# A change to a kernel

A Trainium2 kernel in raw Bass. Each change is traced through the code before it is run; then its result is given, and at the end why.

## The inputs

From the reference program:

~~~python
D_MODEL = 2048
BATCH = 1
SEQ = 256
DEPTH = 1
N_META = 16
EPS = 1e-6
HG_HEADS = 8
HG_KDIM = 128
HG_VDIM = 128
HG_WIDTH_K = HG_HEADS * HG_KDIM
HG_WIDTH_V = HG_HEADS * HG_VDIM
HG_CHUNK = 64
AT_HEADS = 8
AT_HDIM = 128
AT_WIDTH = AT_HEADS * AT_HDIM
IDX_HEADS = 16
IDX_HDIM = 64
IDX_TOPK_MAX = 256
Q_BLOCK = 128
D_FF = 5632
CONV_W = 3
IN_SIZES = (HG_WIDTH_K, HG_WIDTH_K, HG_WIDTH_V, HG_WIDTH_V,
            AT_WIDTH, AT_WIDTH, AT_WIDTH,
            IDX_HEADS * IDX_HDIM, IDX_HDIM, IDX_HEADS,
            D_MODEL, D_MODEL)
D_IN = sum(IN_SIZES)
kernel_name = "hgrn2_dsa_gated_hybrid_block"
_drawn_inputs = setup_inputs
def setup_inputs(seed: int = 0) -> dict:
    key = jax.random.key(seed)
    ks = jax.random.split(key, 20)
    nrm = jax.random.normal
    f32 = jnp.float32
    def gain(k, shape):
        return 1.0 + 0.02 * nrm(k, shape, f32)
    return {
        "x": nrm(ks[0], (BATCH, SEQ, D_MODEL), f32),
        "meta_tokens": nrm(ks[1], (N_META, D_MODEL), f32),
        "attn_norm_w": gain(ks[2], (DEPTH, D_MODEL)),
        "w_in": nrm(ks[3], (DEPTH, D_MODEL, D_IN), f32) * D_MODEL ** -0.5,
        "hgrn_lb_logits": 0.5 * nrm(ks[4], (DEPTH + 1, HG_WIDTH_K), f32),
        "hgrn_norm_w": gain(ks[5], (DEPTH, HG_VDIM)),
        "idx_k_norm_w": gain(ks[6], (DEPTH, IDX_HDIM)),
        "w_branch_hgrn": nrm(ks[7], (DEPTH, HG_WIDTH_V, D_MODEL), f32) * HG_WIDTH_V ** -0.5,
        "w_branch_dsa": nrm(ks[8], (DEPTH, AT_WIDTH, D_MODEL), f32) * AT_WIDTH ** -0.5,
        "w_out": nrm(ks[9], (DEPTH, D_MODEL, D_MODEL), f32) * D_MODEL ** -0.5,
        "ffn_norm_w": gain(ks[10], (DEPTH, D_MODEL)),
        "w_ffn_gate": nrm(ks[11], (DEPTH, D_MODEL, D_FF), f32) * D_MODEL ** -0.5,
        "w_ffn_up": nrm(ks[12], (DEPTH, D_MODEL, D_FF), f32) * D_MODEL ** -0.5,
        "ffn_conv_w": nrm(ks[13], (DEPTH, CONV_W, D_FF), f32) * CONV_W ** -0.5,
        "ffn_conv_b": 0.01 * nrm(ks[14], (DEPTH, D_FF), f32),
        "w_ffn_down": nrm(ks[15], (DEPTH, D_FF, D_MODEL), f32) * D_FF ** -0.5,
        "final_norm_w": gain(ks[16], (D_MODEL,)),
    }
def setup_inputs(seed=0):
    import zlib
    import numpy as np
    out = dict(_drawn_inputs(seed))
    spreads = {}
    factors = {'attn_norm_w': 2.87,
     'hgrn_lb_logits': 2.773,
     'hgrn_norm_w': 6.902,
     'idx_k_norm_w': 3.861,
     'ffn_norm_w': 3.937,
     'ffn_conv_b': 28.5,
     'final_norm_w': 8.42}
    for name, (base, spread) in spreads.items():
        noise = np.random.default_rng([zlib.crc32(name.encode()), seed]).standard_normal(out[name].shape)
        drawn = base * np.exp(spread * noise) if base else spread * noise
        out[name] = __import__('jax').numpy.asarray(drawn.astype(out[name].dtype))
    for name, factor in factors.items():
        out[name] = (out[name] * factor).astype(out[name].dtype)
    return out
~~~

## The kernel

This version passes the check below. Parts that the changes do not touch are left out, as marked.

~~~python
from contextlib import ExitStack
import concourse.bass as bass
from concourse import mybir
F32 = mybir.dt.float32
F32R = mybir.dt.float32r
ACT = mybir.ActivationFunctionType
ALU = mybir.AluOpType
AX = mybir.AxisListType
ds = bass.ds
P = 128
D = 2048
KT = D // P
META, SEQ = 16, 256
T = META + SEQ
T0 = META - 2
TQ = T - T0
HEADS = 8
FF = 5632
FT = FF // P
FH = FT // 2
CH = 16
NC = T // CH
IDXH = 16
TOPK = 64
EPS = 1e-6
SCALE = float(P) ** -0.5
BIG = 2.0 ** 100
FUTURE = -2.0 ** 126
TAKEN = -2.0 ** 127
U_IQ = 0
U_KI = U_IQ + 8
U_QFI = U_KI + 2
U_GATE = U_QFI + 24
U_ATT = U_GATE + 32
U_G = U_ATT + 24
U_MERGE = U_G + 8
U_OUT = U_MERGE + 16
U_FF = U_OUT + 16
U_DOWN = U_FF + 2 * FH
U_FF2 = U_DOWN + FH
U_DOWN2 = U_FF2 + 2 * FH
U_END = U_DOWN2 + FH
C_HQ, C_HG, C_AQ, C_IQ, C_IK, C_IW, C_GA, C_GB = 0, 3072, 4096, 7168, 8192, 8256, 8272, 10320
V_ATTN, V_FFN, V_LB0, V_LB1, V_HGN, V_IDXK, V_CB = 0, 16, 32, 40, 48, 49, 50
V_A = 94
V_C0, V_C1, V_B = 0, 44, 88
V_C2, V_FIN, V_C = 0, 44, 60
ZB = HEADS * T * 4
class Steps:
    def __init__(self, sem):
        self.sem, self.base, self.per, self.i, self.j = sem, 0, 0, None, 0
    def enter(self, i, per):
        self.base, self.i, self.per, self.j = self.base + self.j, i, per, 0
    def leave(self, times):
        assert self.j == self.per, (self.j, self.per)
        self.base, self.i, self.j = self.base + self.per * times, None, 0
    def value(self):
        return self.base + self.j if self.i is None else self.i * self.per + (self.base + self.j)
    def link(self, eng, ins):
        ins.then_inc(self.sem, 1)
        self.j += 1
        eng.wait_ge(self.sem, self.value())
def hybrid_block(nc, x, meta_tokens, attn_norm_w, w_in, hgrn_lb_logits, hgrn_norm_w, idx_k_norm_w,
# ... lines 64 to 66 left out
    with ctx:
        SLAB = 212832
        ctx.enter_context(nc.sbuf_tensor("slab", [P, SLAB // 4], F32))
        ORIGIN = 16512
        def at(name, offset, shape, dt=F32):
            size = 4
            for n in shape[1:]:
                size *= n
            assert offset + size <= SLAB, (name, offset + size)
            return nc.alloc_sbuf_tensor_at(name, shape, dt, offset=ORIGIN + offset, align_bytes=8)
# ... lines 77 to 81 left out
        UA = 98304
        u_hi = at("u_hi", UA, [P, KT, T], F32R)
        u_lo = at("u_lo", UA + 17408, [P, KT, T], F32R)
        m_hi = at("m_hi", UA, [P, KT, TQ], F32R)
        m_lo = at("m_lo", UA + 17408, [P, KT, TQ], F32R)
        R = [133120 + ZB * j for j in range(9)]
        BIAS = R[8]
        STG = BIAS + 2304
        CON = STG + 4112
        x_tok = [at(f"x_tok{i}", R[0] + 8192 * i, [P, D]) for i in range(3)]
        junk = at("junk", R[0] + 24576, [P, D])
        vec_rows = at("vec_rows", R[7], [P, 3, P])
        z_qf = at("z_qf", R[0], [P, 2 * HEADS, T])
        z_q, z_k = z_qf[:, 0:HEADS, :], z_qf[:, HEADS:2 * HEADS, :]
        z_v = at("z_v", R[2], [P, HEADS, T])
        band = at("band", R[3], [CH, HEADS, T])
        z_b = at("z_b", R[4], [P, HEADS, T])
        sig = at("sig", R[5], [P, HEADS, T])
        iq = at("iq", R[6], [P, 8, TQ])
        k_raw = at("k_raw", R[5], [P, T])
        k_sq = at("k_sq", R[5] + 1088, [P, T])
        k_rs = at("k_rs", R[5] + 2176, [P, T])
        iw_raw = at("iw_raw", R[5] + 3264, [P, TQ])
        relu = [[at(f"relu{a}{t}", R[7] + 1088 * (2 * a + t), [P, T]) for t in range(2)] for a in range(2)]
        score = [at(f"score{t}", R[7] + 4352 + 1088 * t, [P, T]) for t in range(2)]
        top8 = at("top8", R[7] + 6528, [P, 8])
        ki = at("ki", R[7] + 6592, [P, T])
        diff = [at(f"diff{a}", R[5] + 2176 * a, [P, 2 * NC, CH]) for a in range(2)]
        pairs = [at(f"pairs{a}", R[5] + 4352 + 2176 * a, [P, 2 * NC, CH]) for a in range(2)]
        z_att = at("z_att", R[4], [P, 24, T])
        state = at("state", R[7], [P, HEADS, P])
        k_tok = at("k_tok", R[7] + 4096, [CH, 4, P])
        v_tok = at("v_tok", R[7] + 6144, [CH, 4, P])
        iq_st = [at(f"iq_st{a}", STG + 1024 * a, [P, SEQ]) for a in range(2)]
        gate_st = [at(f"gate_st{a}", STG + 1032 * a, [P, TQ]) for a in range(2)]
        k_st = [at(f"k_st{a}", STG + 2048 * a, [P, HEADS, CH]) for a in range(2)]
        v_st = [at(f"v_st{a}", STG + 2048 * a + 512, [P, HEADS, CH]) for a in range(2)]
        q_st = [at(f"q_st{a}", STG + 2048 * a + 1024, [P, HEADS, CH]) for a in range(2)]
        a_st = [at(f"a_st{a}", STG + 2048 * a + 1536, [CH, HEADS, CH]) for a in range(2)]
        qkv_st = at("qkv_st", STG, [P, 3, T])
        probs = at("probs", R[7], [P, 2, T])
        v_keys = at("v_keys", R[7] + 2176, [P, 3, P])
        p_keys = at("p_keys", R[7] + 3712, [P, 2, SEQ])
        p_meta = at("p_meta", R[7] + 5760, [CH, TQ])
        probs2 = at("probs2", R[7] + 6792, [2, CH])
        stat = at("stat", R[7] + 6880, [P, 12])
        ya_hi = at("ya_hi", R[4], [P, HEADS, TQ], F32R)
        ya_lo = at("ya_lo", R[5], [P, HEADS, TQ], F32R)
        z_g = at("z_g", R[3], [P, HEADS, TQ])
        o_sq = at("o_sq", R[0], [P, HEADS, TQ])
        o_rs = at("o_rs", R[1], [P, HEADS, TQ])
# ... lines 133 to 149 left out
        ident = at("ident", CON, [P, P])
# ... lines 151 to 162 left out
        ps = [ctx.enter_context(nc.psum_tensor(f"ps{i}", [P, 512], F32)) for i in range(8)]
        gate_spill = nc.dram_tensor("gate_spill", (P, 2 * KT, TQ), F32).ap()
        def sem(name):
            return ctx.enter_context(nc.semaphore(name))
# ... lines 167 to 205 left out
        scanned = sem("scanned")
        diff_ready = sem("diff_ready")
        decay_ready = sem("decay_ready")
        pair_ready = sem("pair_ready")
        band_used = sem("band_used")
        band_taken = sem("band_taken")
        prep_e = sem("prep_e")
        prep_d = sem("prep_d")
        prep_x = sem("prep_x")
        prep_done = sem("prep_done")
        spill_copied = sem("spill_copied")
        spilled = [sem("spilled0"), sem("spilled1")]
        staged = sem("staged")
        turned = sem("turned")
        tok_copied = sem("tok_copied")
        step_done = sem("step_done")
        state_ready = sem("state_ready")
        qkv_staged = sem("qkv_staged")
        v_turned = sem("v_turned")
        logits = sem("logits")
        v_copied = sem("v_copied")
        max_ready = sem("max_ready")
        exp_done = sem("exp_done")
        p_ready = sem("p_ready")
        p_turned = sem("p_turned")
# ... lines 231 to 279 left out
        N_PANELS = U_END // 2
# ... lines 281 to 283 left out
        def _(sp):
# ... lines 285 to 296 left out
            for half in range(2):
                sp.dma_start(vec_rows[V_IDXK:V_IDXK + 1, 0, 64 * half:64 * half + 64],
                             idx_k_norm_w).then_inc(vec_in, 16)
            def load(p, slot, source, guarded=True):
                if guarded:
                    sp.wait_ge(lo_ready, 2 * p - 2)
                sp.dma_start(raw[slot][:], source).then_inc(landed[slot], 16)
            def columns(first, count, source, c0):
                with sp.Fori(0, count // 2) as i:
                    for b in range(2):
                        load(2 * i + (first + b), (first + b) % 2, source[:, :, ds(512 * i + (c0 + 256 * b), 256)])
# ... lines 308 to 326 left out
            for half, (u_ff, u_down) in enumerate(((U_FF, U_DOWN), (U_FF2, U_DOWN2))):
                with sp.Fori(0, FH // 2) as i:
                    for b, src in ((0, wg_cols), (1, wu_cols)):
                        load(2 * i + (u_ff // 2 + b), (u_ff // 2 + b) % 2,
                             src[:, :, ds(256 * i + half * FH * P, 256)])
                def down(p, slot, row):
                    sp.wait_ge(lo_ready, 2 * p - 2)
                    sp.dma_start(raw_d[slot], wd_rows[:, row, :]).then_inc(landed[slot], 16)
                first = u_down // 2
                down(first, first % 2, slice(half * FH, half * FH + 2))
# ... lines 337 to 344 left out
        def _(pool):
            steps = Steps(pool_step)
            for tile in (ident, bias2, onehot):
                pool.memset(tile[:], 0.0).then_inc(pool_step, 1)
            pool.memset(ones[:], 1.0).then_inc(consts, 1)
            pool.memset(keep[:], 1.0).then_inc(pool_step, 1)
# ... lines 351 to 365 left out
                    pool.tensor_copy(iq_st[j][:], iq[:, ds(2 * i + j, 1), 2:TQ].rearrange("p a t -> p (a t)"))\
                        .then_inc(iq_staged, 1)
            pool.wait_ge(score_added, IDXH + 2)
            for t in range(2):
                pool.affine_select(out=score[t][:], in_=score[t][:], compare_op=ALU.is_ge, fill=FUTURE,
                                   base=META + P * t, pattern=[[-1, T]], channel_multiplier=1)\
                    .then_inc(score_masked, 1)
            for t in range(2):
                pool.wait_ge(chosen, t + 1)
                pool.affine_select(out=bias[:, t, :], in_=bias[:, t, :], compare_op=ALU.is_ge, fill=-BIG,
                                   base=META + P * t, pattern=[[-1, T]], channel_multiplier=1)\
                    .then_inc(bias_ready, 1)
            pool.wait_ge(prep_done, 4)
            pool.wait_ge(band_taken, 5)
            pool.wait_ge(spilled[0], 16 * 16)
            pool.wait_ge(spilled[1], 16 * 16)
            def stage(c, slot):
                tok = ds(c * CH, CH)
                pool.tensor_copy(k_st[slot][:], z_k[:, :, tok]).then_inc(staged, 1)
                pool.tensor_copy(v_st[slot][:], z_v[:, :, tok]).then_inc(staged, 1)
                pool.tensor_copy(q_st[slot][:], z_q[:, :, tok]).then_inc(staged, 1)
                pool.tensor_copy(a_st[slot][:], band[:, :, tok]).then_inc(staged, 1)
            for c in range(2):
                stage(c, c)
            with pool.Fori(1, 8) as i:
                for b in range(2):
                    pool.wait_ge(step_done, 4 * i + (2 * b - 2))
                    stage(2 * i + b, b)
            pool.wait_ge(step_done, 2 * (NC - 1) - 2)
            stage(NC - 1, (NC - 1) % 2)
            def stage_head(h):
                for n in range(3):
                    pool.tensor_copy(qkv_st[:, n, :], z_att[:, ds(h + 8 * n, 1), :].rearrange("p a t -> p (a t)"))\
                        .then_inc(qkv_staged, 1)
            pool.wait_ge(step_done, 2 * NC)
            pool.wait_ge(z_free, U_G - 32 + 2)
            stage_head(0)
            with pool.Fori(1, 8) as h:
                pool.wait_ge(logits, h)
                stage_head(h)
            def gate_pair(n, slot):
                pool.dma_start(gates[slot][:], gate_spill[:, :, :].rearrange("p (g k) t -> p g k t", g=2)
                               [:, :, n, :]).then_inc(gate_in[slot], 16)
            pool.wait_ge(qkv_staged, 3 * HEADS)
            for n in range(4):
                gate_pair(n, n)
            with pool.Fori(1, 4) as i:
                for a in range(4):
                    pool.wait_ge(m_ready, 4 * i + (a - 3))
                    pool.dma_start(gates[a][:], gate_spill[:, :, :].rearrange("p (g k) t -> p g k t", g=2)
                                   [:, :, ds(4 * i + a, 1), :].rearrange("p g k t -> p g (k t)"))\
                        .then_inc(gate_in[a], 16)
            def x_panel(slot, cols):
                pool.dma_start(x_st[slot][:, 1:3, :], x_rows[:, :, cols]).then_inc(x_st_in[slot], 16)
                pool.dma_start(x_st[slot][0:META, 0, :], meta_tokens[:, cols]).then_inc(x_st_in[slot], 16)
            def squares(n, tile, last=False):
                pool.wait_ge(out_free, n + 3)
                src = h_res[:, tile, :].rearrange("p a t -> p (a t)")
                steps.link(pool, pool.tensor_tensor(h_sq[:], src, src, ALU.mult))
                ins = pool.tensor_tensor(ssq[:], ssq[:], h_sq[:], ALU.add)
                if last:
                    ins.then_inc(ssq_ready, 1)
                else:
                    steps.link(pool, ins)
# ... lines 430 to 444 left out
        def _(pe):
            mm = nc.tensor.matmul
            def products(acc, s, ks, mov_hi, mov_lo, wk=None, first=0, last=KT - 1):
                for k in ks:
                    mm(acc, w_hi[s][:, k, :], mov_hi(k), start=(k == first), stop=False)
                    mm(acc, w_hi[s][:, k, :], mov_lo(k), start=False, stop=False)
                    ins = mm(acc, w_lo[s][:, k, :], mov_hi(k), start=False, stop=(k == last))
                return ins
            def tokens(t0, hi=u_hi, lo=u_lo, end=T):
                return lambda k: hi[:, k, t0:end], lambda k: lo[:, k, t0:end]
            def project(n, s, bank, t0, parts=((0, KT),), between=()):
                pe.wait_ge(lo_ready, n + 1)
                for q, (a, b) in enumerate(parts):
                    ins = products(ps[bank][:, 0:T - t0], s, range(a, b), *tokens(t0))
                    if q == len(parts) - 1:
                        ins.then_inc(projected, 1)
                    if q < len(between):
                        between[q]()
# ... lines 463 to 468 left out
            for k in range(KT):
# ... lines 470 to 476 left out
                ins.then_inc(x_turned, 1)
            pe.wait_ge(ul_ready, KT)
            with pe.Fori(0, 2) as i:
                for u in range(4):
# ... lines 481 to 486 left out
            pe.wait_ge(key_sq, 1)
            mm(ps[2][:, 0:T], ones[:], k_sq[:], start=True, stop=True).then_inc(key_sum, 1)
            pe.wait_ge(z_free, 12)
            for t in range(2):
# ... lines 491 to 512 left out
            with pe.Fori(0, 4) as i:
                for u in range(8):
                    n = U_GATE + u
                    pe.wait_ge(gates_free, 8 * i + (u + 1))
                    project(8 * i + n, n % 4, n % 2, T0)
                    if u == 0:
                        pe.wait_ge(band_taken, i + 1)
                    for s in (2 * u, 2 * u + 1):
                        pe.wait_ge(pair_ready, 16 * i + (s + 1))
                        for a in range(2):
                            o = ps[2 + a][0:CH, 0:T].rearrange("p (c t) -> p c t", t=CH)[:, :, s:CH]
                            r = pairs[s % 2][:, NC * a:NC * a + NC, s:CH]
                            ins = mm(o, onehot[:, 15 - s:31 - s], r, start=(s == 0), stop=(s == CH - 1))
                        ins.then_inc(band_used, 1)
            def turn(k, slot, h0, wait_stage):
                pe.wait_ge(staged, wait_stage)
                for j in range(4):
                    nc.tensor.transpose(ps[2][0:CH, P * j:P * j + P], k_st[slot][:, h0 + j, :], ident[:])
                for j in range(4):
                    ins = nc.tensor.transpose(ps[3][0:CH, P * j:P * j + P], v_st[slot][:, h0 + j, :], ident[:])
                ins.then_inc(turned, 1)
            def step(k, slot, h0, update=True):
                pe.wait_ge(tok_copied, 2 * k + 2)
                pe.wait_ge(state_ready, k + 2)
                for j in range(4):
                    mm(ps[5][:, CH * j:CH * j + CH], state[:, h0 + j, :], q_st[slot][:, h0 + j, :],
                       start=(j == 0), stop=False, skip_group_check=True)
                for j in range(4):
                    ins = mm(ps[5][:, CH * j:CH * j + CH], v_tok[:, j, :], a_st[slot][:, h0 + j, :],
                             start=False, stop=True, skip_group_check=True)
                if update:
                    for j in range(4):
                        ins = mm(ps[4][:, P * j:P * j + P], k_tok[:, j, :], v_tok[:, j, :], start=True, stop=True)
                ins.then_inc(step_done, 1)
            pe.wait_ge(gates_free, 32 + 2)
            with pe.Fori(0, 2) as i:
                k = 0
                for u in range(12):
                    n = U_ATT + u
                    pe.wait_ge(z_free, 12 * i + (n - 32 + 1))
                    def half(k):
                        c = k // 2
                        return 16 * i + k, c % 2, 4 * (k % 2), 32 * i + 4 * (c + 1)
                    kk, slot, h0, st = half(k)
                    turn(kk, slot, h0, st)
                    if u % 3 == 0:
                        k2, slot2, h02, st2 = half(k + 1)
                        def mid(a=(kk, slot, h0), b=(k2, slot2, h02, st2)):
                            step(*a)
                            turn(*b)
                        project(12 * i + n, n % 4, n % 2, 0, ((0, 8), (8, KT)),
                                (mid, lambda b=(k2, slot2, h02): step(*b)))
                        k += 2
                    else:
                        project(12 * i + n, n % 4, n % 2, 0, ((0, 8), (8, KT)),
                                (lambda a=(kk, slot, h0): step(*a),))
                        k += 1
            for k in (32, 33):
                turn(k, 0, 4 * (k % 2), 4 * NC)
                step(k, 0, 4 * (k % 2), False)
            pe.wait_ge(o_sq_ready, 2)
            for h in range(HEADS):
                if h >= 6:
                    pe.wait_ge(o_std, h - 5)
                mm(ps[2 + h % 6][:, 0:TQ], ones[:], o_sq[:, h, :], start=True, stop=True).then_inc(o_sum, 1)
            pe.wait_ge(o_std, HEADS)
            with pe.Fori(0, 2) as i:
                for u in range(4):
                    pe.wait_ge(qkv_staged, 12 * i + 3 * (u + 1))
                    for m, (a, b) in enumerate(((0, META), (META, META + P), (META + P, T))):
                        ins = nc.tensor.transpose(ps[6][0:b - a, P * m:P * m + P], qkv_st[:, 2, a:b], ident[:])
                    ins.then_inc(v_turned, 1)
                    for t in range(2):
                        mm(ps[4 + t][:, 0:T], qkv_st[:, 0, META + P * t:META + P * t + P], qkv_st[:, 1, :],
                           start=True, stop=True)
                    mm(ps[4][0:2, T:T + CH], qkv_st[:, 0, T0:META], qkv_st[:, 1, 0:CH],
                       start=True, stop=True).then_inc(logits, 1)
                    def turn_p(i=i, u=u):
                        pe.wait_ge(p_ready, 4 * i + (u + 1))
                        pe.wait_ge(v_copied, 8 * i + 2 * (u + 1))
                        for t in range(2):
                            nc.tensor.transpose(ps[7][0:CH, 2 + P * t:2 + P * t + P], probs[:, t, 0:META], ident[:])
                            for m in range(2):
                                nc.tensor.transpose(ps[6][:, SEQ * m + P * t:SEQ * m + P * t + P],
                                                    probs[:, t, META + P * m:META + P * m + P], ident[:])
                        nc.tensor.transpose(ps[7][0:CH, 0:2], probs2[:], ident[0:2, 0:2]).then_inc(p_turned, 1)
                    def values(i=i, u=u):
                        pe.wait_ge(p_copied, 8 * i + 2 * (u + 1))
                        pe.wait_ge(ya_ready, 4 * i + (u + 1))
                        mm(ps[2][:, 0:TQ], v_keys[0:CH, 0, :], p_meta[:], start=True, stop=False)
                        mm(ps[2][:, 2:TQ], v_keys[:, 1, :], p_keys[:, 0, :], start=False, stop=False)
                        mm(ps[2][:, 2:TQ], v_keys[:, 2, :], p_keys[:, 1, :], start=False, stop=True)\
                            .then_inc(pv_done, 1)
# ... lines 606 to 626 left out
            with pe.Fori(0, 4) as i:
                for u in range(4):
# ... lines 629 to 636 left out
                    nc.tensor.transpose(ps[bank][:, 0:META], x_st[u // 2][0:META, 0, P * (u % 2):P * (u % 2) + P],
                                        ident[0:META, 0:META]).then_inc(xt_turned, 1)
                    pe.wait_ge(lo_ready, 4 * i + (n + 1))
                    products(ps[u % 2][:, 0:TQ], n % 4, range(KT), lambda k: m_hi[:, k, :], lambda k: m_lo[:, k, :])\
                        .then_inc(projected, 1)
            pe.wait_ge(ssq_ready, 1)
            mm(ps[4][:, 0:TQ], ones[:], ssq[:], start=True, stop=True).then_inc(ssq_sum, 1)
            for half, (u_ff, u_down) in enumerate(((U_FF, U_DOWN), (U_FF2, U_DOWN2))):
                if half == 0:
# ... lines 646 to 648 left out
                with pe.Fori(0, FH // 2) as i:
                    for u in range(4):
# ... lines 651 to 658 left out
                        ins.then_inc(projected, 1)
                def down(n, s, u, tile, half=half):
                    pe.wait_ge(lo_ready, n + 1)
                    first = isinstance(tile, int) and tile == 0
# ... lines 663 to 704 left out
        def _(act):
            activation = nc.scalar.activation
            def settle():
                act.wait_ge(consts, 6)
            def round_unit(n, m, landed_at):
                if m > 3:
                    act.wait_ge(projected, n - 3)
                if m % 2 == 0:
                    act.wait_ge(landed[(m // 2) % 2], landed_at)
                activation(w_hi[m % 4][:], raw[(m // 2) % 2][:, :, P * (m % 2):P * (m % 2) + P], ACT.Copy)\
                    .then_inc(hi_ready, 1)
            def ahead(n):
                if n + 3 < U_END:
                    round_unit(n + 3, n + 3, landed_by[(n + 3) // 2])
            def pace(n0, per, times):
                out = []
                for u in range(per):
                    units = [n0 + 3 + u + per * t for t in range(times)]
                    if units[-1] >= U_END:
                        return None
                    at = [landed_by[m // 2] for m in units]
                    grows = {b - a for a, b in zip(at, at[1:])}
                    if len(grows) > 1:
                        return None
                    out.append(grows.pop())
                return out
            def loop(n0, per, times, body, early=0):
                full = times
                while full > 1 and pace(n0 + early, per, full) is None:
                    full -= 1
                if full > 1:
                    grows = pace(n0 + early, per, full)
                    with act.Fori(0, full) as i:
                        for u in range(per):
                            m = n0 + early + u + 3
                            body(i, u, lambda m=m, g=grows[u]: round_unit(per * i + m, m, g * i + landed_by[m // 2]))
                for i in range(full if full > 1 else 0, times):
                    for u in range(per):
                        body(i, u, lambda n=n0 + early + per * i + u: ahead(n))
            act.wait_ge(consts, 6)
            activation(spare[:, 0:1], eps[:], ACT.Copy).then_inc(gates_free, 2)
            activation(spare[:, 1:2], eps[:], ACT.Copy).then_inc(relu_done, 4)
            act.wait_ge(z_free, 2)
            act.wait_ge(x_in, 48)
# ... lines 749 to 770 left out
            ahead(9)
            def score_unit(i, u, split):
                act.wait_ge(scored, 4 * i + (u + 1))
                act.wait_ge(score_added, 4 * i + (u + 1))
                for t in range(2):
                    activation(relu[u % 2][t][:], ps[2 + 2 * (u % 2) + t][:, 0:T], ACT.Relu).then_inc(relu_done, 1)
                split()
            loop(U_QFI, 4, 4, score_unit)
            for u in range(8):
                n = U_QFI + 16 + u
                ahead(n)
                if u == 1:
                    act.wait_ge(z_free, U_QFI + 16 + 2)
                    activation(sig[:], z_k[:], ACT.Sigmoid).then_inc(sig_ready, 1)
                    act.wait_ge(sig_ready, 1)
                    activation(z_k[:], z_k[:], ACT.Sigmoid, scale=-1.0).then_inc(sig_ready, 1)
                if u == 2:
                    activation(z_q[:], z_q[:], ACT.Silu).then_inc(sig_ready, 1)
# ... lines 789 to 791 left out
            def decays(i, u):
                for s in (2 * u, 2 * u + 1):
                    act.wait_ge(diff_ready, 16 * i + (s + 1))
                    activation(diff[s % 2][:, :, s:CH], diff[s % 2][:, :, s:CH], ACT.Exp).then_inc(decay_ready, 1)
            def gate_unit(i, u, split):
                if u == 0:
                    decays(i, 0)
# ... lines 799 to 804 left out
                act.wait_ge(projected, 8 * i + (U_GATE + u + 1))
                activation(gate_st[b][:], ps[(U_GATE + u) % 2][:, 0:TQ], ACT.Copy).then_inc(gates_free, 1)
                act.wait_ge(gates_free, 8 * i + (u + 3))
                act.dma_start(gate_spill[:, ds(8 * i + u, 1), :].rearrange("p a t -> p (a t)"), gate_st[b][:])\
                    .then_inc(spilled[b], 16)
                if u == 7:
                    act.wait_ge(pair_ready, 16 * i + 16)
                    settle()
                    zb = z_b[:].rearrange("p h t -> p (h t)")[:, ds(2 * T * i, 2 * T)]
                    activation(diff[0][:].rearrange("p c t -> p (c t)"), zb, ACT.Exp).then_inc(prep_e, 1)
                    act.wait_ge(prep_d, i + 1)
                    dec = decay[:].rearrange("p h c -> p (h c)")[:, ds(2 * NC * i, 2 * NC)]
                    activation(dec, dec, ACT.Exp).then_inc(prep_x, 1)
                    activation(diff[1][:].rearrange("p c t -> p (c t)"), zb, ACT.Exp).then_inc(prep_x, 1)
                    for q in range(2):
                        act.wait_ge(spilled[q], 64 * i + 64)
            loop(U_GATE, 8, 4, gate_unit)
            def copy_tok(k):
                act.wait_ge(turned, k + 1)
                activation(k_tok[:].rearrange("p a b -> p (a b)"), ps[2][0:CH, :], ACT.Copy).then_inc(tok_copied, 1)
                activation(v_tok[:].rearrange("p a b -> p (a b)"), ps[3][0:CH, :], ACT.Copy).then_inc(tok_copied, 1)
            def att_unit(i, u, split):
                k = 4 * (u // 3) + (0, 2, 3)[u % 3]
                copy_tok(16 * i + k)
                split()
                if u % 3 == 0:
                    copy_tok(16 * i + (k + 1))
            loop(U_ATT, 12, 2, att_unit)
            act.wait_ge(staged, 4 * NC)
            act.wait_ge(state_ready, 2 * (NC - 1) + 2)
            edge = T - CH
            copy_tok(32)
            activation(o_sq[:, :, 0:edge - T0], z_v[:, :, T0:edge], ACT.Square).then_inc(o_sq_ready, 1)
            copy_tok(33)
            act.wait_ge(state_ready, 2 * NC + 2)
            activation(o_sq[:, :, edge - T0:TQ], z_v[:, :, edge:T], ACT.Square).then_inc(o_sq_ready, 1)
            for h in range(HEADS):
                act.wait_ge(o_sum, h + 1)
                activation(o_rs[:, h, :], ps[2 + h % 6][:, 0:TQ], ACT.Sqrt, bias=eps[:], scale=1.0 / P)\
                    .then_inc(o_std, 1)
            def head_unit(i, u, split):
                h1 = 4 * i + (u + 1)
                act.wait_ge(v_turned, h1)
                activation(v_keys[0:CH, 0, :], ps[6][0:CH, 0:P], ACT.Copy).then_inc(v_copied, 1)
                activation(v_keys[:, 1:3, :], ps[6][:, P:3 * P].rearrange("p (a b) -> p a b", a=2), ACT.Copy)\
                    .then_inc(v_copied, 1)
# ... lines 851 to 857 left out
                act.wait_ge(p_turned, h1)
                activation(p_keys[:].rearrange("p a b -> p (a b)"), ps[6][:], ACT.Copy).then_inc(p_copied, 1)
                activation(p_meta[:], ps[7][0:CH, 0:TQ], ACT.Copy).then_inc(p_copied, 1)
                act.wait_ge(pv_done, h1)
                settle()
# ... lines 863 to 866 left out
            for h in range(HEADS + 1):
                if h < HEADS:
                    activation(z_g[:, h, :], z_g[:, h, :], ACT.Silu).then_inc(g_ready, 1)
                if h:
                    act.wait_ge(o_gated, h)
                    activation(yh_hi[:, h - 1, :], z_v[:, h - 1, T0:T], ACT.Copy).then_inc(yh_hi_ready, 1)
            def merge_unit(i, u, split):
                act.wait_ge(gate_in[u], 16 * i + 16)
                activation(gates[u][:], gates[u][:], ACT.Sigmoid).then_inc(gate_sig, 1)
                split()
                act.wait_ge(m_sum, 4 * i + (u + 1))
                settle()
                activation(m_hi[:, ds(4 * i + u, 1), :].rearrange("p a t -> p (a t)"), gates[u][:, 0, :], ACT.Copy)\
                    .then_inc(mh_ready, 1)
            ahead(U_MERGE)
            loop(U_MERGE, 4, 4, merge_unit, early=1)
            def out_unit(i, u, split):
                act.wait_ge(xt_turned, 4 * i + (u + 1))
                settle()
                activation(h_res[:, ds(4 * i + u, 1), :].rearrange("p a t -> p (a t)"), ps[2 + u % 2][:, T0:T],
                           ACT.Copy).then_inc(xt_ready, 1)
                split()
            loop(U_OUT, 4, 4, out_unit, early=1)
# ... lines 890 to 897 left out
            for half, (u_ff, u_down) in enumerate(((U_FF, U_DOWN), (U_FF2, U_DOWN2))):
                def ff_unit(i, u, split, half=half):
                    split()
                    if u < 2:
                        act.wait_ge(ff_taken, 4 * i + (2 * FH * half + u + 5))
                        activation(conv[u][:], conv[u][:], ACT.Silu).then_inc(silu_ready, 1)
                    else:
                        a = u - 2
                        act.wait_ge(ff_taken, 4 * i + (2 * FH * half + u + 5))
                        settle()
                        activation(hid_hi[:, ds(2 * i + a, 1), :].rearrange("p a t -> p (a t)"), conv[a][:], ACT.Copy)\
                            .then_inc(hidh_ready, 1)
# ... lines 910 to 922 left out
            for t in range(2):
                for j in range(4):
                    act.wait_ge(f_turned, 4 * t + j + 1)
                    activation(out_tok[:, t, 512 * j:512 * j + 512], ps[4 * t + j][:], ACT.Copy).then_inc(f_copied, 1)
        @block.vector
        def _(dve):
# ... lines 929 to 931 left out
            def rest(n, m):
                dve.wait_ge(hi_ready, n + 1)
                v.tensor_tensor(w_lo[m % 4][:], raw[(m // 2) % 2][:, :, P * (m % 2):P * (m % 2) + P],
                                w_hi[m % 4][:].bitcast(F32), ALU.subtract).then_inc(lo_ready, 1)
            def ahead(n, m):
                if isinstance(n, int) and n + 3 >= U_END:
                    return
                rest(n + 3, m + 3)
# ... lines 940 to 1002 left out
            def top_keys(t, rounds):
                for r in range(rounds):
                    link(v.max(top8[:], score[t][:]))
                    link(v.match_replace(score[t][:], top8[:], score[t][:], TAKEN))
            for u in range(8):
# ... lines 1008 to 1010 left out
                if u < 4:
                    top_keys(u // 2, 4)
                    if u % 2:
                        t = u // 2
                        link(v.tensor_scalar(bias[:, t, :], score[t][:], TAKEN, BIG, ALU.is_equal, ALU.mult))
                        v.tensor_scalar(bias[:, t, :], bias[:, t, :], -BIG, None, ALU.add).then_inc(chosen, 1)
                if u == 4:
                    dve.wait_ge(sig_ready, 2)
# ... lines 1019 to 1029 left out
                dve.wait_ge(projected, m + 1)
                v.tensor_copy(z_v[:, u, :], ps[m % 2][:, 0:T]).then_inc(z_free, 1)
            zf = lambda z, i: z[:].rearrange("p h t -> p (h t)")[:, ds(2 * T * i, 2 * T)]\
                .rearrange("p (c t) -> p c t", t=CH)
            def differences(i, u):
                for s in (2 * u, 2 * u + 1):
                    v.tensor_tensor(diff[s % 2][:, :, s:CH], zf(z_b, i)[:, :, s:CH],
                                    zf(z_b, i)[:, :, s:s + 1].to_broadcast([P, 2 * NC, CH - s]), ALU.subtract)\
                        .then_inc(diff_ready, 1)
            dve.wait_ge(sig_ready, 3)
            with dve.Fori(0, 4) as i:
                steps.enter(i, 17)
                for u in range(8):
# ... lines 1043 to 1045 left out
                    for s in (2 * u, 2 * u + 1):
                        w = CH - s
                        dve.wait_ge(decay_ready, 16 * i + (s + 1))
                        link(v.tensor_tensor(diff[s % 2][:, :, s:CH], diff[s % 2][:, :, s:CH],
                                             zf(z_k, i)[:, :, s:s + 1].to_broadcast([P, 2 * NC, w]), ALU.mult))
                        if s >= 2:
                            dve.wait_ge(band_used, 16 * i + (s - 1))
                        v.tensor_tensor(pairs[s % 2][:, :, s:CH], diff[s % 2][:, :, s:CH],
                                        zf(z_q, i)[:, :, s:CH], ALU.mult).then_inc(pair_ready, 1)
                    if u < 7:
                        dve.wait_ge(pair_ready, 16 * i + 2 * (u + 1))
                        differences(i, u + 1)
                    ahead(8 * i + m, m)
                dve.wait_ge(band_used, 16 * i + 16)
                for a in range(2):
                    ins = v.tensor_copy(band[:, ds(2 * i + a, 1), :].rearrange("p a t -> p (a t)"),
                                        ps[2 + a][0:CH, 0:T])
                ins.then_inc(band_taken, 1)
                dec = decay[:].rearrange("p h c -> p (h c)")[:, ds(2 * NC * i, 2 * NC)]\
                    .rearrange("p (c a) -> p c a", a=1)
                link(v.tensor_copy(dec, zf(z_b, i)[:, :, CH - 1:CH]))
                dve.wait_ge(prep_e, i + 1)
                v.tensor_tensor(zf(z_b, i), dec.to_broadcast([P, 2 * NC, CH]), zf(z_b, i), ALU.subtract)\
                    .then_inc(prep_d, 1)
                v.tensor_tensor(zf(z_q, i), zf(z_q, i), diff[0][:], ALU.mult)
                dve.wait_ge(prep_x, 2 * i + 2)
                v.tensor_tensor(zf(z_k, i), zf(z_k, i), diff[1][:], ALU.mult).then_inc(prep_done, 1)
                dve.wait_ge(prep_done, i + 1)
            steps.leave(4)
            v.memset(state[:], 0.0).then_inc(state_ready, 2)
            def advance(k, c, h0, update=True):
                dve.wait_ge(step_done, k + 1)
                o = v.tensor_copy(z_v[:, h0:h0 + 4, ds(c * CH, CH)],
                                  ps[5][:, 0:4 * CH].rearrange("p (h t) -> p h t", h=4))
                if not update:
                    o.then_inc(state_ready, 1)
                    return
                s = state[:, h0:h0 + 4, :]
                link(v.tensor_tensor(s, s, decay[:, h0:h0 + 4, ds(c, 1)].to_broadcast([P, 4, P]), ALU.mult))
                v.tensor_tensor(s, ps[4][:].rearrange("p (h e) -> p h e", h=4), s, ALU.add).then_inc(state_ready, 1)
            with dve.Fori(0, 2) as i:
                steps.enter(i, 16)
                for u in range(12):
                    m = U_ATT + u
                    k = 4 * (u // 3) + (0, 2, 3)[u % 3]
                    ahead(12 * i + m, m)
                    advance(16 * i + k, 8 * i + k // 2, 4 * (k % 2))
                    dve.wait_ge(projected, 12 * i + (m + 1))
                    v.tensor_copy(z_att[:, ds(12 * i + u, 1), :].rearrange("p a t -> p (a t)"), ps[m % 2][:, 0:T])\
                        .then_inc(z_free, 1)
                    if u % 3 == 0:
                        advance(16 * i + k + 1, 8 * i + (k + 1) // 2, 4 * ((k + 1) % 2))
# ... lines 1098 to 1165 left out
            with dve.Fori(0, 4) as i:
                for u in range(4):
# ... lines 1168 to 1170 left out
                    h = h_res[:, ds(4 * i + u, 1), :].rearrange("p a t -> p (a t)")
                    v.tensor_tensor(h, ps[u % 2][:, 0:TQ], h, ALU.add).then_inc(out_free, 1)
                    ahead(4 * i + (m + 1), m + 1)
            dve.wait_ge(h_std, 1)
            dve.wait_ge(out_free, 18)
            link(v.reciprocal(h_rs[:], h_rs[:]))
            def scale(k, b, vec=None):
                v.scalar_tensor_tensor(u_tmp[b][:], h_res[:, k, :].rearrange("p a t -> p (a t)"), vec_a[:, vec], h_rs[:],
                                       ALU.mult, ALU.mult).then_inc(u2_ready, 1)
            def low_part(k, n, b):
                dve.wait_ge(u2h_ready, n + 1)
                v.tensor_tensor(m_lo[:, k, :].rearrange("p a t -> p (a t)"), u_tmp[b][:],
                                m_hi[:, k, :].rearrange("p a t -> p (a t)").bitcast(F32), ALU.subtract)\
                    .then_inc(u2l_ready, 1)
# ... lines 1185 to 1193 left out
            for half, (u_ff, u_down) in enumerate(((U_FF, U_DOWN), (U_FF2, U_DOWN2))):
# ... lines 1195 to 1198 left out
                    def low(a):
                        dve.wait_ge(hidh_ready, 2 * i + (FH * half + a + 1))
                        j = ds(2 * i + a, 1)
                        v.tensor_tensor(hid_lo[:, j, :].rearrange("p a t -> p (a t)"), conv[a][:],
                                        hid_hi[:, j, :].rearrange("p a t -> p (a t)").bitcast(F32), ALU.subtract)\
                            .then_inc(hidl_ready, 1)
# ... lines 1205 to 1231 left out
                for b in range(8):
# ... lines 1233 to 1235 left out
                    bank = ps[(b + 4 * (half + 1)) % 8]
                    v.tensor_tensor(h, bank[:].rearrange("p (g t) -> p g t", g=2), h, ALU.add).then_inc(down_added, 1)
            dve.wait_ge(f_std, 1)
            link(v.reciprocal(f_rs[:], f_rs[:]))
# ... lines 1240 to 1242 left out
_INS = ['x', 'meta_tokens', 'attn_norm_w', 'w_in', 'hgrn_lb_logits', 'hgrn_norm_w', 'idx_k_norm_w',
        'w_branch_hgrn', 'w_branch_dsa', 'w_out', 'ffn_norm_w', 'w_ffn_gate', 'w_ffn_up',
        'ffn_conv_w', 'ffn_conv_b', 'w_ffn_down', 'final_norm_w']
def kernel(**inputs):
# ... lines 1247 to 1251 left out
    for name in _INS:
        a = np.ascontiguousarray(inputs[name])
        arrays[f"in_{name}_dram"] = a
        args.append(nc.dram_tensor(f"in_{name}_dram", a.shape, mybir.dt.from_np(a.dtype), kind="ExternalInput").ap())
    args.append(nc.dram_tensor("out_0_dram", (1, SEQ, D), F32, kind="ExternalOutput").ap())
# ... lines 1257 to 1260 left out
~~~

## The check

Each version is built for the chip and then run in the instruction-level simulator with its race detector on. The run must end, and the outputs must be finite and agree with the reference within bounds. A version can fail by a data race, a semaphore race, a deadlock, NaN or inf, wrong values, a read of memory that it has not written, or a refusal by the build. The simulator fills memory that was never written with NaN and refuses most reads of bytes that still belong to an earlier tile.

## Change 1, to the kernel above

~~~diff
--- before.py
+++ after.py
@@ -45,6 +45,7 @@
 V_A = 94
 V_C0, V_C1, V_B = 0, 44, 88
 V_C2, V_FIN, V_C = 0, 44, 60
+UPDATE_BANKS = (3, 4, 6, 7)
 ZB = HEADS * T * 4
 class Steps:
     def __init__(self, sem):
@@ -94,7 +95,8 @@
         z_qf = at("z_qf", R[0], [P, 2 * HEADS, T])
         z_q, z_k = z_qf[:, 0:HEADS, :], z_qf[:, HEADS:2 * HEADS, :]
         z_v = at("z_v", R[2], [P, HEADS, T])
-        band = at("band", R[3], [CH, HEADS, T])
+        band = at("band", R[3], [P, HEADS, T])
+        band_rows = at("band_rows", R[6], [CH, HEADS, T])
         z_b = at("z_b", R[4], [P, HEADS, T])
         sig = at("sig", R[5], [P, HEADS, T])
         iq = at("iq", R[6], [P, 8, TQ])
@@ -110,14 +112,12 @@
         pairs = [at(f"pairs{a}", R[5] + 4352 + 2176 * a, [P, 2 * NC, CH]) for a in range(2)]
         z_att = at("z_att", R[4], [P, 24, T])
         state = at("state", R[7], [P, HEADS, P])
-        k_tok = at("k_tok", R[7] + 4096, [CH, 4, P])
-        v_tok = at("v_tok", R[7] + 6144, [CH, 4, P])
+        kv_tok = at("kv_tok", R[7] + 4096, [P, 2, P])
         iq_st = [at(f"iq_st{a}", STG + 1024 * a, [P, SEQ]) for a in range(2)]
         gate_st = [at(f"gate_st{a}", STG + 1032 * a, [P, TQ]) for a in range(2)]
-        k_st = [at(f"k_st{a}", STG + 2048 * a, [P, HEADS, CH]) for a in range(2)]
-        v_st = [at(f"v_st{a}", STG + 2048 * a + 512, [P, HEADS, CH]) for a in range(2)]
-        q_st = [at(f"q_st{a}", STG + 2048 * a + 1024, [P, HEADS, CH]) for a in range(2)]
-        a_st = [at(f"a_st{a}", STG + 2048 * a + 1536, [CH, HEADS, CH]) for a in range(2)]
+        kv_st = [at(f"kv_st{a}", STG + 2048 * a, [P, 2, HEADS, 32]) for a in range(2)]
+        q_st = [at(f"q_st{a}", R[7] + 5120 + 1024 * a, [P, HEADS, CH]) for a in range(2)]
+        a_st = [at(f"a_st{a}", R[7] + 5632 + 1024 * a, [P, HEADS, CH]) for a in range(2)]
         qkv_st = at("qkv_st", STG, [P, 3, T])
         probs = at("probs", R[7], [P, 2, T])
         v_keys = at("v_keys", R[7] + 2176, [P, 3, P])
@@ -215,6 +215,9 @@
         prep_done = sem("prep_done")
         spill_copied = sem("spill_copied")
         spilled = [sem("spilled0"), sem("spilled1")]
+        band_zeroed = sem("band_zeroed")
+        band_spread = sem("band_spread")
+        pads_zeroed = sem("pads_zeroed")
         staged = sem("staged")
         turned = sem("turned")
         tok_copied = sem("tok_copied")
@@ -375,15 +378,26 @@
                 pool.affine_select(out=bias[:, t, :], in_=bias[:, t, :], compare_op=ALU.is_ge, fill=-BIG,
                                    base=META + P * t, pattern=[[-1, T]], channel_multiplier=1)\
                     .then_inc(bias_ready, 1)
-            pool.wait_ge(prep_done, 4)
+            pool.memset(band[:], 0.0).then_inc(band_zeroed, 1)
+            pool.wait_ge(band_zeroed, 1)
             pool.wait_ge(band_taken, 5)
+            for j in range(4):
+                pool.dma_start(band[32 * j:32 * j + CH, :, :].rearrange("s (a j) t -> s j a t", j=4)[:, j, :, :],
+                               band_rows[:].rearrange("s (a j) t -> s j a t", j=4)[:, j, :, :])\
+                    .then_inc(band_spread, 16)
             pool.wait_ge(spilled[0], 16 * 16)
             pool.wait_ge(spilled[1], 16 * 16)
+            for tile in kv_st:
+                pool.memset(tile[:], 0.0).then_inc(pads_zeroed, 1)
+            pool.wait_ge(pads_zeroed, 2)
+            pool.wait_ge(prep_done, 4)
             def stage(c, slot):
                 tok = ds(c * CH, CH)
-                pool.tensor_copy(k_st[slot][:], z_k[:, :, tok]).then_inc(staged, 1)
-                pool.tensor_copy(v_st[slot][:], z_v[:, :, tok]).then_inc(staged, 1)
+                pool.tensor_copy(kv_st[slot][:, 0, :, 0:CH], z_k[:, :, tok]).then_inc(staged, 1)
+                pool.tensor_copy(kv_st[slot][:, 1, :, 0:CH], z_v[:, :, tok]).then_inc(staged, 1)
                 pool.tensor_copy(q_st[slot][:], z_q[:, :, tok]).then_inc(staged, 1)
+                if isinstance(c, int) and c == 0:
+                    pool.wait_ge(band_spread, 64)
                 pool.tensor_copy(a_st[slot][:], band[:, :, tok]).then_inc(staged, 1)
             for c in range(2):
                 stage(c, c)
@@ -524,51 +538,46 @@
                             r = pairs[s % 2][:, NC * a:NC * a + NC, s:CH]
                             ins = mm(o, onehot[:, 15 - s:31 - s], r, start=(s == 0), stop=(s == CH - 1))
                         ins.then_inc(band_used, 1)
-            def turn(k, slot, h0, wait_stage):
+            def turn(slot, h0, wait_stage):
                 pe.wait_ge(staged, wait_stage)
-                for j in range(4):
-                    nc.tensor.transpose(ps[2][0:CH, P * j:P * j + P], k_st[slot][:, h0 + j, :], ident[:])
-                for j in range(4):
-                    ins = nc.tensor.transpose(ps[3][0:CH, P * j:P * j + P], v_st[slot][:, h0 + j, :], ident[:])
+                for n in range(2):
+                    ins = nc.tensor.transpose(ps[2][:, P * n:P * n + P],
+                                              kv_st[slot][:, n, h0:h0 + 4, :].rearrange("p h t -> p (h t)"), ident[:])
                 ins.then_inc(turned, 1)
             def step(k, slot, h0, update=True):
-                pe.wait_ge(tok_copied, 2 * k + 2)
+                pe.wait_ge(tok_copied, k + 1)
                 pe.wait_ge(state_ready, k + 2)
+                o = ps[5][:, 0:4 * CH]
+                mm(o, kv_tok[:, 1, :], a_st[slot][:, h0:h0 + 4, :].rearrange("p h t -> p (h t)"),
+                   start=True, stop=False, skip_group_check=True)
                 for j in range(4):
-                    mm(ps[5][:, CH * j:CH * j + CH], state[:, h0 + j, :], q_st[slot][:, h0 + j, :],
-                       start=(j == 0), stop=False, skip_group_check=True)
-                for j in range(4):
-                    ins = mm(ps[5][:, CH * j:CH * j + CH], v_tok[:, j, :], a_st[slot][:, h0 + j, :],
+                    ins = mm(o[:, CH * j:CH * j + CH], state[:, h0 + j, :], q_st[slot][:, h0 + j, :],
                              start=False, stop=True, skip_group_check=True)
                 if update:
                     for j in range(4):
-                        ins = mm(ps[4][:, P * j:P * j + P], k_tok[:, j, :], v_tok[:, j, :], start=True, stop=True)
+                        tok = slice(32 * j, 32 * j + CH)
+                        ins = mm(ps[UPDATE_BANKS[j]][:, 0:P], kv_tok[tok, 0, :], kv_tok[tok, 1, :],
+                                 start=True, stop=True)
                 ins.then_inc(step_done, 1)
+            def half_chunk(i, k):
+                c = k // 2
+                return 16 * i + k, c % 2, 4 * (k % 2), 32 * i + 4 * (c + 1)
+            when = ([(1, 4), (12, 16)], [(8, 12)], [(5, 9)])
             pe.wait_ge(gates_free, 32 + 2)
             with pe.Fori(0, 2) as i:
-                k = 0
                 for u in range(12):
                     n = U_ATT + u
                     pe.wait_ge(z_free, 12 * i + (n - 32 + 1))
-                    def half(k):
-                        c = k // 2
-                        return 16 * i + k, c % 2, 4 * (k % 2), 32 * i + 4 * (c + 1)
-                    kk, slot, h0, st = half(k)
-                    turn(kk, slot, h0, st)
-                    if u % 3 == 0:
-                        k2, slot2, h02, st2 = half(k + 1)
-                        def mid(a=(kk, slot, h0), b=(k2, slot2, h02, st2)):
-                            step(*a)
-                            turn(*b)
-                        project(12 * i + n, n % 4, n % 2, 0, ((0, 8), (8, KT)),
-                                (mid, lambda b=(k2, slot2, h02): step(*b)))
-                        k += 2
-                    else:
-                        project(12 * i + n, n % 4, n % 2, 0, ((0, 8), (8, KT)),
-                                (lambda a=(kk, slot, h0): step(*a),))
-                        k += 1
+                    cuts, jobs = [0], []
+                    for j, (t_turn, t_step) in enumerate(when[u % 3]):
+                        kk, slot, h0, st = half_chunk(i, 4 * (u // 3) + (0, 2, 3)[u % 3] + j)
+                        cuts += [t_turn, t_step]
+                        jobs += [lambda a=(slot, h0, st): turn(*a), lambda a=(kk, slot, h0): step(*a)]
+                    if cuts[-1] < KT:
+                        cuts.append(KT)
+                    project(12 * i + n, n % 4, n % 2, 0, tuple(zip(cuts, cuts[1:])), jobs)
             for k in (32, 33):
-                turn(k, 0, 4 * (k % 2), 4 * NC)
+                turn(0, 4 * (k % 2), 4 * NC)
                 step(k, 0, 4 * (k % 2), False)
             pe.wait_ge(o_sq_ready, 2)
             for h in range(HEADS):
@@ -821,14 +830,16 @@
             loop(U_GATE, 8, 4, gate_unit)
             def copy_tok(k):
                 act.wait_ge(turned, k + 1)
-                activation(k_tok[:].rearrange("p a b -> p (a b)"), ps[2][0:CH, :], ACT.Copy).then_inc(tok_copied, 1)
-                activation(v_tok[:].rearrange("p a b -> p (a b)"), ps[3][0:CH, :], ACT.Copy).then_inc(tok_copied, 1)
+                activation(kv_tok[:].rearrange("p a b -> p (a b)"), ps[2][:, 0:2 * P], ACT.Copy).then_inc(tok_copied, 1)
             def att_unit(i, u, split):
                 k = 4 * (u // 3) + (0, 2, 3)[u % 3]
-                copy_tok(16 * i + k)
-                split()
                 if u % 3 == 0:
+                    copy_tok(16 * i + k)
+                    split()
                     copy_tok(16 * i + (k + 1))
+                else:
+                    split()
+                    copy_tok(16 * i + k)
             loop(U_ATT, 12, 2, att_unit)
             act.wait_ge(staged, 4 * NC)
             act.wait_ge(state_ready, 2 * (NC - 1) + 2)
@@ -1058,7 +1069,7 @@
                     ahead(8 * i + m, m)
                 dve.wait_ge(band_used, 16 * i + 16)
                 for a in range(2):
-                    ins = v.tensor_copy(band[:, ds(2 * i + a, 1), :].rearrange("p a t -> p (a t)"),
+                    ins = v.tensor_copy(band_rows[:, ds(2 * i + a, 1), :].rearrange("p a t -> p (a t)"),
                                         ps[2 + a][0:CH, 0:T])
                 ins.then_inc(band_taken, 1)
                 dec = decay[:].rearrange("p h c -> p (h c)")[:, ds(2 * NC * i, 2 * NC)]\
@@ -1082,7 +1093,9 @@
                     return
                 s = state[:, h0:h0 + 4, :]
                 link(v.tensor_tensor(s, s, decay[:, h0:h0 + 4, ds(c, 1)].to_broadcast([P, 4, P]), ALU.mult))
-                v.tensor_tensor(s, ps[4][:].rearrange("p (h e) -> p h e", h=4), s, ALU.add).then_inc(state_ready, 1)
+                for j in range(4):
+                    ins = v.tensor_tensor(state[:, h0 + j, :], ps[UPDATE_BANKS[j]][:, 0:P], state[:, h0 + j, :], ALU.add)
+                ins.then_inc(state_ready, 1)
             with dve.Fori(0, 2) as i:
                 steps.enter(i, 16)
                 for u in range(12):
~~~

### Trace

1. The hunks in order.
- `UPDATE_BANKS = (3, 4, 6, 7)`: one PSUM bank per head of a half-chunk.
- `band` at R[3] grows to 128 partitions. The new `band_rows` [16, 8, 272] sits at R[6].
- `k_tok`/`v_tok` become `kv_tok` [P, 2, P]. `kv_st` is [P, 2, 8, 32] at STG. `q_st` and `a_st` move to R[7].
- Semaphores `band_zeroed`, `band_spread` and `pads_zeroed` are added.
- Pool: a memset of `band`, four DMAs, memsets of `kv_st`, and `prep_done` waited later.
- PE: `turn`, `step` and the schedule `when`.
- ACT: one copy per half-chunk, after `split()` in two units of three.
- DVE: `band_rows` as target of the copies, and four adds from four banks.

2. Layout. ZB = 8·272·4 = 8704 bytes. In R[7], `state` takes 0–4096 and `kv_tok` 4096–5120. `q_st[0]` is 5120–5632, `a_st[0]` 5632–6144, `q_st[1]` 6144–6656 and `a_st[1]` 6656–7168. The old token tiles reached 8192, so the footprint shrinks. Each `kv_st` is 2·8·32·4 = 2048 bytes, so the pair fills 4096 of the 4112 before CON. Nothing new overlaps within the phase.

3. Can Pool write `q_st` over live bytes of `score`, `top8` or `ki`? `q_st` is staged after `prep_done` 4. The last `score` read feeds `chosen`, which Pool waited on twice. The `ki` matmuls precede the relus and `score_added`, waited at IDXH + 2. At the far end, `p_keys` and `p_meta` overwrite the area in the head phase, after PE passed `o_sq_ready` 2; that rests on `state_ready` 2·NC + 2 and so on every step; DVE's first write of `stat` comes after it waited `step_done` 34. Both ends are ordered.

4. Is the early `pool.memset(band[:], 0.0)` safe? R[3] earlier held the tail of `junk`: R[0] + 24576 + 8192 = 32768, which is 6656 bytes into R[3]. That belongs to the input norm, upstream of the scores, and Pool has waited `chosen` 2. `z_qf` ends at R[2] and `z_v` at R[3]. The tiles in the left-out layout lines are not judged.

5. `band_rows` at R[6]: `iq` was there, read by Pool into `iq_st` before scoring; DVE writes `band_rows` after the gate work. `pairs[1]` ends at R[5] + 8704, exactly R[6]. Does `z_att`, which covers R[4] to R[6], overwrite `band_rows` while the DMAs read? Its tiles 16–23 lie in R[6] and are written on trip i = 1. Pool waits `band_spread` 64 before copying `a_st` of chunk 0; PE's first turn waits `staged` 4, and DVE waits `projected` and `step_done` after it. The chain holds.

6. Are the four DMAs right? For j, the view `"s (a j) t -> s j a t"` picks heads j and 4 + j; rows 0–15 go to partitions 32j..32j+15. Shape is [16, 2, 272] on both sides, partitions on dim 0. The Trainium skill warns that intermediate counts on a shared DMA semaphore tell nothing; here only the full 4·16 = 64 is waited. The memset precedes, with `pool.wait_ge(band_zeroed, 1)`. `band_taken` 5 is a starting 1 plus four trips, as the PE wait `i + 1` also implies. The increment sits on the second of two DVE copies; VectorE is a strict FIFO queue by the Trainium skill.

7. Values. `kv_st[:, n, h0:h0+4, :]` is a contiguous [128, 128] block, transposed to row 32j + s = token s of head h0 + j. Rows 32j+16..32j+31 come from zeroed columns, because `pads_zeroed` 2 is waited before staging. For h0 = 4, partitions 32j.. of `a_st` hold nonzero data only at heads j and 4 + j, so the slice is block diagonal. One K = 128 matmul therefore gives all four heads' `v·a`. All of `a_st` is written: `band` is zeroed on every partition.

8. PSUM accumulation on bank 5. The wide matmul has `start=True` over 64 columns; the four state products follow with `start=False` on 16 columns each. The bits were just set, so these add. No second clear occurs. DVE read the previous contents before `state_ready` k + 2, which precedes the overwrite.

9. Update matmuls: K = 16 at start partitions 0, 32, 64, 96, both operands alike, output 128 partitions by 128 columns. Is 96 legal? The Trainium skill lists 0/32/64/96 as row tile positions. Different row tiles of one tiling mode may not write one bank and 32-partition quadrant at once; `UPDATE_BANKS[j]` gives each its own bank. Matmuls complete in order, so `step_done` on the last covers all four.

10. Are banks 3, 4, 6 and 7 free? Bank 3 was read by the band copies, behind `band_taken`, then `staged`. Banks 6 and 7 come back in the norm and head phases after all steps. Across steps, DVE's four adds finish before `state_ready`, on the last add. Step k + 1 waits it before any matmul.

11. `ps[2]` and `kv_tok` reuse. PE order is always turn k, step k, turn k + 1. Step k waits `tok_copied` k + 1, so ACT has read `ps[2]` before turn k + 1. ACT waits `turned` k + 2 before the next copy, and that lies behind step k. Count: one copy per half-chunk, matching `k + 1`.

12. Schedule by hand. u % 3 == 0: cuts 0, 1, 4, 12, 16, four jobs. u % 3 == 1: 0, 8, 12, 16. u % 3 == 2: 0, 5, 9, 16. `between[q]()` runs after part q, so the step at 16 comes after the `projected` increment. Half-chunks are 0, 1 / 2 / 3, then 4, 5 / 6 / 7, up to 15; trip 1 gives 16 to 31.

13. Deadlock from the reordered ACT? In unit n, `split()` rounds unit n + 3 and waits `projected` n, met by unit n − 1. For u % 3 == 0: copy k, split, copy k + 1. DVE does `ahead`, advance k, the projected copy, then advance k + 1. Step k + 1 needs advance k, which needs step k and ACT's split; neither needs unit n's projection. For the other units, `split()` precedes the copy, but unit n − 1's `projected` does not depend on this copy. If n − 1 ended with a step, its copy k + 1 came before. No cycle appears, and the last trip has the same shape.

14. Staging: chunk c waits `step_done` 2c − 2, all steps of chunk c − 2; i = 1, b = 0 gives 2, and chunk 16 gives 30. `staged` is still four per chunk: PE waits 32i + 4(c + 1). The `isinstance` wait fires only for chunk 0.

15. DVE state. The multiply is linked before the four adds. The next multiply on the same heads comes two advances later, behind another linked multiply. Links stay at one per advance, 16 per trip, as `steps.enter(i, 16)` asserts. Each add has one PSUM input.

16. Weighing. No fault was followed to a failure. The riskiest access is the update matmul at partition 96 on a K = 16 tile, closed by the row-position rule and the separate `UPDATE_BANKS`. The remaining doubt is a builder check on that operand and the unprinted tiles. The forecast is that the version should pass.

Verdict before the run: it passes the check (chance of passing: 78 in 100).

### Result

The version passed the check.

## Why change 1 passed

A near version failed with a data race:

~~~text
PsumBankConflict: PSUM bank conflict (core 0): PE WRITE(ps4) and the earlier PE WRITE(ps4) both use PSUM bank 4, partitions 0-31, and nothing orders them: the earlier instruction is PE instruction #3402 and engine PE is only synchronized with PE instructions through #3387. PSUM collision: two Tensor Engine matmuls from different row tiles (stationary operands at SBUF partitions 0 and 32, tiling mode 32x128) write the same PSUM bank quadrant (partitions 0-127 and 0-127) without ordering. The PE array runs different row tiles of one tiling mode concurrently; on trn2 this is NRT error 1004 (PSUM_COLLISION) at 4 or more fp32 columns per matmul and silently wrong sums at 1-2 columns.
[cut]
~~~

From that version to this one:

~~~diff
--- before.py
+++ after.py
@@ -46,4 +46,5 @@
 V_C0, V_C1, V_B = 0, 44, 88
 V_C2, V_FIN, V_C = 0, 44, 60
+UPDATE_BANKS = (3, 4, 6, 7)
 ZB = HEADS * T * 4
 class Steps:
@@ -556,5 +557,5 @@
                     for j in range(4):
                         tok = slice(32 * j, 32 * j + CH)
-                        ins = mm(ps[4][:, P * j:P * j + P], kv_tok[tok, 0, :], kv_tok[tok, 1, :],
+                        ins = mm(ps[UPDATE_BANKS[j]][:, 0:P], kv_tok[tok, 0, :], kv_tok[tok, 1, :],
                                  start=True, stop=True)
                 ins.then_inc(step_done, 1)
@@ -1093,5 +1094,7 @@
                 s = state[:, h0:h0 + 4, :]
                 link(v.tensor_tensor(s, s, decay[:, h0:h0 + 4, ds(c, 1)].to_broadcast([P, 4, P]), ALU.mult))
-                v.tensor_tensor(s, ps[4][:].rearrange("p (h e) -> p h e", h=4), s, ALU.add).then_inc(state_ready, 1)
+                for j in range(4):
+                    ins = v.tensor_tensor(state[:, h0 + j, :], ps[UPDATE_BANKS[j]][:, 0:P], state[:, h0 + j, :], ALU.add)
+                ins.then_inc(state_ready, 1)
             with dve.Fori(0, 2) as i:
                 steps.enter(i, 16)
~~~

The weakest place is the state update in `step`. Its four matmuls now read `kv_tok[tok, 0, :]` with `tok = slice(32 * j, 32 * j + CH)`, so their stationary operands start at partitions 0, 32, 64 and 96. They are four different row tiles, issued back to back with nothing between them. The rule comes from the PSUM page of the Trainium skill and from the message: different row tiles of one tiling mode of the PE run concurrently and must not write one bank quadrant unordered. Completion in program order does not lift it.

The near version wrote `ps[4][:, P * j:P * j + P]`, disjoint columns of one bank. Its run stopped at two PE writes of ps4 from operands at partitions 0 and 32, tiling mode 32x128: likely the j = 0 and j = 1 matmuls of one step. Disjoint columns do not help.

`ps[UPDATE_BANKS[j]][:, 0:P]` with `(3, 4, 6, 7)` gives each row tile its own bank. DVE reads those banks in four adds, with `state_ready` on the last. The next step's `pe.wait_ge(state_ready, k + 2)` therefore keeps reuse apart. The original kernel could use one bank because all its `k_tok[:, j, :]` operands started at partition 0.

On a chip. No chip run of this version is shown, and a pass in the simulator leaves that open.

The trace in hindsight. The forecast was right. Step 9 decided it: it found the four row tiles, the shared-bank rule and the separate banks. Step 10 added the reuse order through `state_ready`.

Step 5 has one false phrase: "DVE writes `band_rows` after the gate work". The two copies stand at the end of each of four trips, the first after `band_used` 16 of 64, while gate units continue. The ordering it concluded still holds.

The pass settles, in the simulator, the doubt about operands at partition 96 and the overlap with unprinted tiles. Steps 4, 10 and 16 rest partly on left-out lines: other users of R[3] and earlier users of banks 6 and 7.

To carry over. When matmul operands move to different 32-partition starts, check that every pair of unordered matmuls from different row tiles of one tiling mode writes different PSUM bank quadrants, since disjoint columns do not separate them. Then check that the reader of all those banks finishes before they are rewritten.
